# A change to a kernel

A Trainium2 kernel in raw Bass. Each change is traced through the code before it is run; then its result is given, and at the end why.

## The inputs

From the reference program:

~~~python
D_MODEL = 2048
BATCH = 1
SEQ = 256
DEPTH = 2
CHUNK = 64
N_MEM = 256
HEAD_DIM = 64
A_HEADS = 16
A_LEFT_CHUNKS = 8
A_BAND = (A_LEFT_CHUNKS + 1) * CHUNK
REL_CLIP = 128
B_HEADS = 16
B_KV_HEADS = 2
B_GROUP = B_HEADS // B_KV_HEADS
B_WINDOW = 128
B_LEFT_CHUNKS = B_WINDOW // CHUNK - 1
ROPE_THETA = 10000.0
A_W = A_HEADS * HEAD_DIM
B_QW = B_HEADS * HEAD_DIM
B_KW = B_KV_HEADS * HEAD_DIM
ATT_IN = 3 * A_W + B_QW + 2 * B_KW
ATT_OUT = A_W + B_QW
D_RNN = D_MODEL
RNN_BLOCKS = 16
RNN_BLOCK_W = D_RNN // RNN_BLOCKS
RNN_CONV = 4
LRU_C = 8.0
XA_HEADS = 4
XA_HEAD_DIM = 128
XA_W = XA_HEADS * XA_HEAD_DIM
D_FF = 5632
FFN_CONV = 3
EPS = 1e-6
N_ATT = (DEPTH + 1) // 2
N_REC = DEPTH // 2
kernel_name = "hybrid_chunked_relpos_swa_sink_rglru_convffn"
~~~

The reference program's inputs, by name, type and shape:

~~~text
x: float32 [1, 256, 2048]
mem: float32 [1, 256, 2048]
att_norm: float32 [1, 2048]
att_w_in: float32 [1, 2048, 4352]
att_a_qnorm: float32 [1, 64]
att_a_knorm: float32 [1, 64]
att_a_relbias: float32 [1, 16, 257]
att_b_qnorm: float32 [1, 64]
att_b_knorm: float32 [1, 64]
att_b_sinks: float32 [1, 16]
att_w_out: float32 [1, 2048, 2048]
rec_norm: float32 [1, 2048]
rec_w_in: float32 [1, 2048, 4096]
rec_conv_w: float32 [1, 4, 2048]
rec_conv_b: float32 [1, 2048]
rec_gate_a_w: float32 [1, 16, 128, 128]
rec_gate_a_b: float32 [1, 2048]
rec_gate_x_w: float32 [1, 16, 128, 128]
rec_gate_x_b: float32 [1, 2048]
rec_lambda: float32 [1, 2048]
rec_w_out: float32 [1, 2048, 2048]
mem_norm: float32 [2048]
xa_norm: float32 [2, 2048]
xa_wq: float32 [2, 2048, 512]
xa_wkv: float32 [2, 2048, 1024]
xa_qnorm: float32 [2, 128]
xa_knorm: float32 [2, 128]
xa_wo: float32 [2, 512, 2048]
ffn_norm: float32 [2, 2048]
ffn_w_up: float32 [2, 2048, 11264]
ffn_conv_w: float32 [2, 3, 11264]
ffn_conv_b: float32 [2, 11264]
ffn_w_down: float32 [2, 5632, 2048]
~~~

## The kernel

This version passes the check below. Parts that the changes do not touch are left out, as marked.

~~~python
import concourse.bass as bass
from concourse import mybir
from contextlib import ExitStack
import numpy as np
P = 128
D_MODEL, SEQ, N_MEM = 2048, 256, 256
KT = D_MODEL // P
TT = SEQ // P
CHUNK, HEAD_DIM = 64, 64
A_HEADS, B_HEADS, B_KV_HEADS, REL_CLIP = 16, 16, 2, 128
XA_HEADS, XA_DIM = 4, 128
XA_W = XA_HEADS * XA_DIM
A_W = A_HEADS * HEAD_DIM
D_FF = 5632
FT = D_FF // P
# ... lines 16 to 18 left out
SLOTS = 4
UE = 1024
COLS = 512
NEG = -1e30
SQ = 32
TOK_DOWN = FT // 2
X_TURNS = {8: (0, 0), 9: (0, 1), 10: (1, 0), 11: (1, 1)}
U_FULL = KT // 2
# ... lines 27 to 41 left out
HALO, RUN = 4, 4 + CHUNK
UP_ITER = FT // 4
MOVES = 16 * 16
FIRST_UNITS = [(b, u) for u in range(U_FULL - 2) for b in range(2)] + [(b, u) for b in range(2) for u in (U_FULL - 2, U_FULL - 1)]
FIRST_SQUARES = {1: (0,), 2: (1,), 3: (2, 3), 4: (4,), 5: (5, 6), 6: (7,)}
FIRST_ADDS = {5: ((0, 2, 2),), 7: ((4, 6, 2),), 8: ((0, 4, 2),), 9: ((0, 1, 1),)}
# ... lines 48 to 53 stand in the diff
        self.sem, self.n, self.i, self.per, self.at = sem, 0, None, 0, 0
    def mark(self, ins):
        ins.then_inc(self.sem, 1)
        self.n += 1
        return self.n
    def need(self, eng, n):
        eng.wait_ge(self.sem, n if self.i is None else n + self.i * self.per)
    def link(self, eng, ins):
        self.need(eng, self.mark(ins))
    def enter(self, i, per):
        self.i, self.per, self.at = i, per, self.n
# ... lines 65 to 67 left out
def trunk(nc, t):
    F, R = mybir.dt.float32, mybir.dt.float32r
    ALU, ACT, X = mybir.AluOpType, mybir.ActivationFunctionType, mybir.AxisListType.X
    ctx = ExitStack()
    with ctx:
        top = [(nc.sbuf_base + 63) // 64 * 64]
        def at(name, offset, shape, dt=F):
            return nc.alloc_sbuf_tensor_at(name, [P] + shape, dt, offset=offset)
        def size(shape):
            n = 4
            for s in shape:
                n *= s
            return (n + 31) // 32 * 32
# ... lines 81 to 84 left out
        def sem(name):
            return ctx.enter_context(nc.semaphore(name))
        XT = top[0]
        xT = sb("xT", [KT, SEQ])
        XG = top[0]
        xg_hl = sb("xg_hl", [KT, 2, SEQ], R)
        xg_hi, xg_lo = xg_hl[:, :, 0, :], xg_hl[:, :, 1, :]
        raw = sb("raw", [SLOTS, UE])
        w_hi = sb("w_hi", [SLOTS, UE], R)
        w_lo = sb("w_lo", [SLOTS, UE], R)
        AR = top[0]
        a_hl = sb("a_hl", [FT, 2, SEQ], R)
        a_hi, a_lo = a_hl[:, :, 0, :], a_hl[:, :, 1, :]
        y_iter = at("y_iter", AR, [UP_ITER, 4, 2, SEQ])
        y_hl = y_iter[:, :, :, :, :].rearrange("p i k h n -> p (i k) h n")
        R1 = AR + size([KT, 2, SEQ])
        R2 = R1 + size([FT - KT, SEQ])
        FFN = top[0]
        UT, ZT = FFN, FFN + size([4, 4, RUN])
        u_t = sb("u_t", [4, 4, RUN])
        z_t = sb("z_t", [4, 4, RUN])
        y_up = at("y_up", UT, [TT, COLS])
        u_dn = at("u_dn", UT, [TT, 4, 4, SQ])
        z_dn = at("z_dn", ZT, [4, TT, 4, SQ])
        kmem = [at("kmem0", FFN, [XA_HEADS, N_MEM]), sb("kmem1", [XA_HEADS, N_MEM])]
        vmem = [at("vmem0", FFN + 4096, [TT, XA_W]), sb("vmem1", [TT, XA_W])]
# ... lines 111 to 116 stand in the diff
        ones = sb("ones", [P])
        gains = sb("gains", [7, KT])
        fconv = sb("fconv", [FT * 2 * 4])
        rconst = sb("rconst", [KT, 8])
# ... lines 121 to 126 left out
        assert top[0] <= nc.sbuf_usable_end, (top[0], nc.sbuf_usable_end)
        memT = at("memT", FFN, [KT, N_MEM])
# ... lines 129 to 170 left out
        sqrt_t = at("sqrt_t", R1 + 20544, [4, SEQ])
        a_rec = at("a_rec", R2, [4, SEQ])
        u_rec = at("u_rec", R2 + 4096, [4, SEQ])
        g_rec = at("g_rec", R2 + 8192, [4, SEQ])
# ... lines 175 to 180 stand in the diff
        hi_done, lo_done, pe_unit = sem("hi_done"), sem("lo_done"), sem("pe_unit")
        gains_in, table_in, bias_in = sem("gains_in"), sem("table_in"), sem("bias_in")
        half_in, hi_half, ident_in = sem("half_in"), sem("hi_half"), sem("ident_in")
        mem_in = [sem(f"mem_in{j}") for j in range(4)]
# ... lines 185 to 198 left out
        proj_free = sem("proj_free")
# ... lines 200 to 202 left out
        up_out, zt_ready, ut_in, halo_done = sem("up_out"), sem("zt_ready"), sem("ut_in"), sem("halo_done")
        tap_done, mid_done, conv_done, gelu_done = sem("tap_done"), sem("mid_done"), sem("conv_done"), sem("gelu_done")
        g_ready, g_hi, g_lo = sem("g_ready"), sem("g_hi"), sem("g_lo")
# ... lines 206 to 208 left out
        a_ready, sqrt_ready, ix_ready, m_ready = sem("a_ready"), sem("sqrt_ready"), sem("ix_ready"), sem("m_ready")
        u_ready, h_ready, gp_ready = sem("u_ready"), sem("h_ready"), sem("gp_ready")
        ry_ready, ry_hi, ry_lo = sem("ry_ready"), sem("ry_hi"), sem("ry_lo")
        sp_exp, sp_done = sem("sp_exp"), sem("sp_done")
# ... lines 213 to 218 stand in the diff
        for name, n in (("tok", N_TOK), ("mem", N_MEMP), ("out0", N_OUT), ("xq0", N_XQ), ("xo0", N_XO), ("up0", N_UP), ("down0", N_DOWN),
                        ("rec", N_REC), ("out1", N_OUT), ("xq1", N_XQ), ("xo1", N_XO), ("up1", N_UP), ("down1", N_DOWN)):
            first[name] = c
# ... lines 222 to 227 stand in the diff
                        ("xo1", N_BLOCKS), ("down1", N_BLOCKS)):
            fblock[name] = n
            n += k
        cblock = {"rec": 0}
# ... lines 232 to 234 left out
        TOK = ["aq", "aq", "ak", "ak", "bkv", "bq", "bq", "av", "av"]
# ... lines 236 to 256 left out
        def times(k, i, per):
            return k if i is None else k + i * per
        def split_hi(act, c, i=None, per=0):
            s = c % SLOTS
            act.wait_ge(raw_full[s], times(16 * (c // SLOTS + 1), i, 16 * (per // SLOTS)))
            if c >= SLOTS:
                act.wait_ge(pe_unit, times(c - SLOTS + 1, i, per))
            nc.scalar.activation(w_hi[:, s, :], raw[:, s, :], ACT.Copy).then_inc(hi_done, 1)
        def split_lo(dve, c, i=None, per=0):
            s = c % SLOTS
# ... lines 267 to 272 stand in the diff
            for k in range(nk):
                if middle and k == nk // 2:
                    middle()
                w = slice(k * P, (k + 1) * P)
                for q, (a, b) in enumerate(((w_hi, hi), (w_hi, lo), (w_lo, hi))):
                    last = nc.tensor.matmul(ps[:, bank, 0:SEQ], a[:, s, w], b[:, k0 + k, :],
                                            start=start and k == 0 and q == 0, stop=stop and k == nk - 1 and q == 2)
            last.then_inc(pe_unit, 1)
        def pair_part(pe, c, k0, ks, x, bank, start, stop, i=None, per=0, ready=None, done=True):
            s = c % SLOTS
            pe.wait_ge(lo_done, times(c + 1, i, per))
# ... lines 284 to 296 left out
            if done:
                last.then_inc(pe_unit, 1)
        def pair_unit(pe, c, k0, x, bank, start, stop, i=None, per=0, ready=None):
            pair_part(pe, c, k0, range(4), x, bank, start, stop, i, per, ready)
        def sum_part(pe, c, ks, x, bank, ready, done=True):
            s = c % SLOTS
            pe.wait_ge(lo_done, c + 1)
# ... lines 304 to 310 left out
            if done:
                last.then_inc(pe_unit, 1)
        def token_unit(pe, c, k0, nk, hi, lo, bank, start, stop, ready=None, bank_free=None, i=None, per=0):
            s, n = c % SLOTS, UE // nk
            if c == 0:
                pe.wait_ge(hi_half, 1)
            else:
                pe.wait_ge(hi_done, times(c + 1, i, per))
            for k in range(nk):
                if ready:
                    ready(k0 + k)
                if c == 0 and k == 1:
                    pe.wait_ge(hi_done, 1)
                for tt in range(TT):
                    if bank_free and k == 0:
                        bank_free(tt)
                    for q, a in enumerate((hi, lo)):
                        nc.tensor.matmul(ps[:, bank + tt, 0:n], a[:, k0 + k, tt * P:tt * P + P], w_hi[:, s, k * n:k * n + n],
                                         start=start and k == 0 and q == 0, stop=False)
            pe.wait_ge(lo_done, times(c + 1, i, per))
            for k in range(nk):
                for tt in range(TT):
                    last = nc.tensor.matmul(ps[:, bank + tt, 0:n], hi[:, k0 + k, tt * P:tt * P + P], w_lo[:, s, k * n:k * n + n],
                                            start=False, stop=stop and k == nk - 1)
            last.then_inc(pe_unit, 1)
# ... lines 336 to 370 left out
        def bcast_act(act, n):
            act.wait_ge(rbc_ps, BC.index(n) + 1)
            nc.scalar.activation(r_bc[:, :], ps[:, 6, 0:SEQ], ACT.Copy).then_inc(rbc_ready, 1)
        def sum_squares(pool, src, tiles):
            ch = chains["pool"]
# ... lines 376 to 386 left out
        def _(sp):
            def unit(s, c):
                sp.dma_start(raw[:, s, :], t["w_stream"][c, :, :] if isinstance(c, int) else
                             t["w_stream"][bass.ds(c, 1), :, :].rearrange("a p n -> (a p) n")).then_inc(raw_full[s], 16)
            def x_part(j):
                k0, k1 = X_PARTS[j], X_PARTS[j + 1]
                sp.dma_start(xT[:, k0:k1, :], t["x_t"][:, k0:k1, :]).then_inc(x_in[j], 16)
            def tables(some):
                for dst, name in some:
                    sp.dma_start(dst, t[name]).then_inc(table_in if some is TABLES else ident_in, 16)
            half = UE // 2
            sp.dma_start(raw[:, 0, 0:half], t["w_stream"][0, :, 0:half]).then_inc(half_in, 16)
            x_part(0)
            sp.dma_start(raw[:, 0, half:UE], t["w_stream"][0, :, half:UE]).then_inc(raw_full[0], 16)
# ... lines 401 to 407 left out
            for c in range(SLOTS, 4 * SLOTS):
                sp.wait_ge(lo_done, c - SLOTS + 1)
# ... lines 410 to 414 left out
            sp.wait_ge(first_used, 2)
            tables(TABLES)
            def units(c0, c1):
                with sp.Fori(c0 // SLOTS, c1 // SLOTS) as i:
                    for s in range(SLOTS):
                        sp.wait_ge(lo_done, i * SLOTS + (s + 1 - SLOTS))
                        unit(s, i * SLOTS + s)
            x_moved = first["up1"] + 6 * SLOTS
            units(4 * SLOTS, x_moved)
            sp.wait_ge(xz_ready, len(X_TURNS))
            sp.wait_ge(xsq_ready, SQ_BEFORE["xo1"] + N_BLOCKS)
            for b in range(4):
                if b:
                    units(x_moved + (b - 1) * SLOTS, x_moved + b * SLOTS)
# ... lines 429 to 435 stand in the diff
                    sp.dma_start(t["out_t"][n, tt, :, :], x_tok[:, n, tt, :]).then_inc(out_done, 16)
            sp.wait_ge(out_done, 16 * 4 * TT)
        def flat(ap):
            return ap.rearrange("p a n -> p (a n)")
        def tiles_at(buf, first_tile, n, i=None, per=0):
            if i is None:
                return flat(buf[:, first_tile:first_tile + n, :])
            return flat(buf[:, bass.ds(i * per + first_tile, n), :])
        def pair_tiles(buf, first_tile, n, i=None, per=0):
            if i is None or isinstance(i, int):
# ... lines 446 to 462 left out
        AFTER = {"out0": XA0, "xo0": FFN0, "out1": XA1, "xo1": FFN1}
        UNITS = {"out0": U_BLOCK, "out1": U_BLOCK, "xo0": U_XA_OUT, "xo1": U_XA_OUT}
# ... lines 465 to 478 left out
        def _(pe):
            def transposes(nb):
# ... lines 481 to 489 left out
                for ft in range(B_KV_HEADS if kv else 4):
                    for tt in range(TT):
                        src = y_sq[:, tt, ft * P:(ft + 1) * P] if kv else y_tok[:, nb % 2, tt, ft * P:(ft + 1) * P]
# ... lines 493 to 519 left out
            def scores(g):
# ... lines 521 to 527 left out
                for j, tile in ((0, 0), (2, 0), (0, 1), (2, 1), (1, 1), (3, 1), (1, 0), (3, 0)):
                    part = slice((j % 2) * 64, (j % 2) * 64 + 64)
# ... lines 530 to 593 left out
            def out_section(name, ready, scale, base):
                units, c0 = UNITS[name], first[name]
# ... lines 596 to 598 left out
                def blocks(i, qs):
                    for q in qs:
                        pe.wait_ge(proj_free, times(fblock[name] + q + 1, i, 4))
                        for u in range(units):
                            pair_unit(pe, c0 + q * units + u, 4 * u, a_hl, 2 * (q % 2), u == 0, u == units - 1,
                                      i, 4 * units, tile_there)
# ... lines 605 to 622 left out
            def cross_attention(l):
                n, c0 = XA_NORM[l], first[f"xq{l}"]
                def head_scores(h):
                    pe.wait_ge(xq_ready, 4 * l + h + 1)
                    for tt in range(TT):
                        tok = slice(tt * P, (tt + 1) * P)
# ... lines 629 to 631 left out
                    for tt in range(TT):
                        tok = slice(tt * P, (tt + 1) * P)
# ... lines 634 to 654 left out
                pe.wait_ge(proj_free, fblock[f"xo{l}"] + 1)
                for u, (h, half) in enumerate(XQ_ORDER):
                    if h == 2 and half == 0:
                        pe.wait_ge(proj_free, fblock[f"xo{l}"] + 2)
# ... lines 659 to 683 left out
                for pos, (kind, j) in enumerate(WOVEN):
                    if kind == "x" and j >= 2:
                        if j >= 4:
                            pe.wait_ge(proj_free, fblock[f"xo{l}"] + 2 + (0, 2, 4, 5)[j - 4] + 1)
                        out_part(j, range(XA_HEADS))
                    if kind == "u":
                        if j == 0:
                            pe.wait_ge(proj_free, fblock[f"xo{l}"] + 2 + 1 + 1)
# ... lines 692 to 694 left out
            def up_section(l):
                c0 = first[f"up{l}"]
                def body(i):
                    for half in range(1 if i is None else 0, 2):
                        if i is None:
                            pe.wait_ge(proj_free, fblock[f"xo{l}"] + 2 + 3 + 1)
                        else:
                            pe.wait_ge(up_out, times(TT * (2 * l * UP_ITER + half - 1), i, 2 * TT))
                        for u in range(8):
                            token_unit(pe, c0 + 8 * half + u, 2 * u, 2, xg_hi, xg_lo, UP_BANK[half], u == 0, u == 7, None, None, i, U_UP)
                body(None)
                with pe.Fori(1, UP_ITER) as i:
                    body(i)
            def last_section():
                c0 = first["down1"]
# ... lines 710 to 725 stand in the diff
                    tok = slice(tt * P, (tt + 1) * P)
                    for k in range(2):
                        for q, (x, w) in enumerate(((a_hi, w_hi), (a_lo, w_hi), (a_hi, w_lo))):
                            last = nc.tensor.matmul(ps[:, 2 + tt, :], x[:, k0 + k, tok], w[:, s, k * COLS:(k + 1) * COLS],
                                                    start=False, stop=k == 1 and q == 2)
                    last.then_inc(tile_ps, 1)
            def down_section():
                def value_there(k):
                    if k % 4 == 0:
                        pe.wait_ge(g_lo, k // 4 + 1)
                for n in range(4):
                    if n < 2:
                        pe.wait_ge(proj_free, fblock["down0"] + n + 1)
# ... lines 739 to 750 left out
            def rec_section():
                c0, f0 = first["rec"], fblock["rec"]
                def block_units(half, c, i, hook=None, ready=None):
                    for u in range(2 * U_BLOCK):
                        q, k = 2 * half + u // U_BLOCK, 4 * (u % U_BLOCK)
                        if k == 0:
                            pe.wait_ge(proj_free, times(f0 + q + 1, i, 4))
# ... lines 758 to 795 left out
        def _(act):
            ch = chains["act"]
# ... lines 798 to 823 left out
            for c in range(N_TOK):
# ... lines 825 to 828 left out
                if c in EVAC:
# ... lines 830 to 836 left out
                    for tt in range(TT):
                        src, cols = ps[:, 2 * (b % 2) + tt, :], COLS
                        if TOK[b] == "bkv":
                            ch.link(act, A(bv[:, tt, :], src[:, P:2 * P], ACT.Copy, scale=r_tok[:, ATT, tt:tt + 1]))
                            cols = P
# ... lines 842 to 847 left out
                if c in EVAC and b in NORMED:
                    cols = P if TOK[b] == "bkv" else COLS
# ... lines 850 to 855 left out
                for nb, b in enumerate(NORMED):
                    if c == TURN[b] + 1:
                        act.wait_ge(yT_ps, nb + 1)
                        aux = 4 + 2 * (nb % 2)
                        for e in range(1 if TOK[b] == "bkv" else 2):
                            src = ps[:, aux + e, :]
# ... lines 862 to 887 left out
            def exps(g):
# ... lines 889 to 894 left out
                for x in range(8):
                    cols = slice(x * SEQ + (0 if g < 4 else CHUNK), (x + 1) * SEQ) if x < 4 else slice(4 * SEQ + (x - 4) * P, 4 * SEQ + (x - 3) * P)
# ... lines 897 to 934 left out
            def out_section(name):
                units, c0, n = UNITS[name], first[name], AFTER[name]
                def body(i, c0, b0):
                    for pos in range(4 * units):
# ... lines 939 to 943 left out
                        if q is not None:
                            act.wait_ge(xsq_used, times(SQ_BEFORE[name] + b0 + q, i, 4))
                            act.wait_ge(proj_free, times(fblock[name] + b0 + q + 3, i, 4))
                            for m in range(2):
                                k = 2 * (b0 + q) + m
                                dst = xg_hi[:, k, :] if i is None else flat(xg_hi[:, bass.ds(i * 8 + k, 1), :])
                                src = xT[:, k, :] if i is None else flat(xT[:, bass.ds(i * 8 + k, 1), :])
                                A(dst, src, ACT.Copy, scale=column(gains_flat, GAIN[n] * KT + k, i, 8)).then_inc(xg_h, 1)
                            part = 2 * (q % 2)
# ... lines 953 to 1000 left out
            def woven(l):
                c0, n, name = first[f"xo{l}"], (FFN0, FFN1)[l], f"xo{l}"
                for pos, (kind, j) in enumerate(WOVEN):
                    split_hi(act, c0 + pos + SLOTS)
                    if kind == "x":
# ... lines 1006 to 1009 left out
                        part = 2 * (j % 2)
# ... lines 1011 to 1037 left out
            def value_slot(l, i, u):
                if isinstance(i, int) and i == UP_ITER:
                    if u == VALUE_AT:
                        taps(l, i, 1, 1, range(4))
                    if u == VALUE_AT + 2:
                        value_hi(l, i, 1)
                    return
                if u in (VALUE_AT, VALUE_AT + 1):
                    x = 2 * (u - VALUE_AT)
                    taps(l, i, 1, 1, (x, x + 1))
                if u == VALUE_AT + 3:
                    value_hi(l, i, 1)
# ... lines 1050 to 1073 left out
            def rec_step(i, u):
# ... lines 1075 to 1108 left out
                if u == 13:
                    act.wait_ge(ry_ready, times(1, i, 1))
                    A(pair_tiles(a_hi, 0, 4, i, 4), u_rec[:, :, :], ACT.Copy).then_inc(ry_hi, 1)
            def down_tiles(n):
                act.wait_ge(pe_unit, first["down0"] + TOK_DOWN * (n + 1))
                if n:
                    act.wait_ge(proj_free, fblock["down0"] + 2 + n)
                else:
                    act.wait_ge(conv_done, 8 * UP_ITER)
                for tt in range(TT):
                    A(y_up[:, tt, :], ps[:, 2 * (n % 2) + tt, :], ACT.Copy).then_inc(dn_out, 1)
            def x_hi(n):
                act.wait_ge(proj_free, fblock["down0"] + 2 + n + 1)
# ... lines 1122 to 1135 left out
            def rec_section():
# ... lines 1137 to 1145 left out
                def body(i):
                    for u in range(2 * U_FULL):
                        rec_step(i, u)
                        split_hi(act, c0 + U_FULL + u + SLOTS, i, 2 * U_FULL)
# ... lines 1150 to 1152 left out
                for u in range(U_FULL):
                    rec_step(3, u)
                    split_hi(act, c0 + 7 * U_FULL + u + SLOTS)
            out_section("out0")
            cross_attention(0)
            up_section(0)
            down_section()
            rec_section()
# ... lines 1161 to 1170 stand in the diff
            V = nc.vector
            def low(dst, src, gain, hi, count):
                V.scalar_tensor_tensor(dst, src, gain, hi.bitcast(F), ALU.mult, ALU.subtract).then_inc(count, 1)
            def mem_tile(k):
                dve.wait_ge(mem_hi, k + 1)
                low(a_lo[:, k, :], memT[:, k, :], gains[:, GAIN[MEM], k:k + 1], a_hi[:, k, :], mem_lo)
# ... lines 1177 to 1179 left out
            def x_add(at, x, n):
                src = x_sq_first[:, x:x + n, :]
                dve.wait_ge(first_sq, x + n)
                V.tensor_tensor(x_sq_first[:, at:at + n, :], x_sq_first[:, at:at + n, :], src, ALU.add).then_inc(first_used, 1)
# ... lines 1184 to 1190 left out
            def mean_squares(nb, squares, hd):
# ... lines 1192 to 1197 left out
                V.tensor_scalar(ss[:, 0:TT * nh], ss[:, 0:TT * nh], 1.0 / hd, EPS, ALU.mult, ALU.add).then_inc(yvar_ready, 1)
            def by_head(nb, nh, hd):
                return rq[:, nb % 2, 0:TT * nh].rearrange("p (t h) -> p t h", t=TT).unsqueeze(3).to_broadcast([P, TT, nh, hd])
            for c in range(N_TOK):
# ... lines 1202 to 1214 left out
                if c == 9:
                    dve.wait_ge(first_used, 4)
                    V.tensor_tensor(acc[:, :], x_sq_first[:, 0, 0:SEQ], x_sq_first[:, 0, SEQ:2 * SEQ], ALU.add).then_inc(acc_ready, 1)
# ... lines 1218 to 1221 left out
                for nb, b in enumerate(NORMED):
                    hd, kv = HEAD_DIM, TOK[b] == "bkv"
                    cols = P if kv else COLS
# ... lines 1225 to 1228 left out
                    if c == EVAC[b] + 2:
                        dve.wait_ge(yrq_ready, nb + 1)
                        ins = V.tensor_tensor(y4, y4, by_head(nb, nh, hd), ALU.mult)
                        if b < 4:
                            ins.then_inc(yn_ready, 1)
# ... lines 1234 to 1250 left out
            def softplus():
                dve.wait_ge(sp_exp, 1)
                z, s1, s2, p = lam[:, 1, :], lam[:, 2, :], lam[:, 3, :], lam[:, 4, :]
# ... lines 1254 to 1355 left out
            def out_section(name):
                units, c0, n = UNITS[name], first[name], AFTER[name]
                def body(i, c0, b0):
                    if i is not None:
                        ch.enter(i, 4)
                    for pos in range(4 * units):
# ... lines 1362 to 1365 left out
                        if q is not None:
                            dve.wait_ge(pe_unit, times(c + 1, i, 4 * units))
                            x = tiles_at(xT, 2 * (b0 + q), 2, i, 8).rearrange("p (a n) -> p a n", a=2)
                            bank = 4 if name == "out1" and b0 == 0 and q == 2 else 2 * (q % 2)
# ... lines 1370 to 1372 left out
                        if q is not None:
                            dve.wait_ge(proj_free, times(fblock[name] + b0 + q + 3, i, 4))
                            for m in range(2):
                                k = 2 * (b0 + q) + m
                                dve.wait_ge(xg_h, times(XG_BEFORE[n] + k + 1, i, 8))
                                if i is None:
                                    dst, src, hi = xg_lo[:, k, :], xT[:, k, :], xg_hi[:, k, :]
                                else:
                                    dst, src, hi = (flat(z[:, bass.ds(i * 8 + k, 1), :]) for z in (xg_lo, xT, xg_hi))
# ... lines 1382 to 1461 left out
            def up_turn(l, i, half):
# ... lines 1463 to 1465 left out
                for tt in range(TT):
                    dve.wait_ge(up_out, times(TT * b + tt + 1, i, 2 * TT))
                    V.transpose(z_t[:, :, :, HALO:RUN].rearrange("p b k (i t) -> p t (b k) i", t=TT)[:, tt, :, :],
                                y_up[:, tt, :].rearrange("p (c j) -> p c j", j=SQ)).then_inc(zt_ready, 1)
            def conv(l, i, back, half, tiles):
# ... lines 1471 to 1473 left out
                for j, count in ((1, mid_done), (0, conv_done)):
                    for m in tiles:
                        dve.wait_ge(tap_done if j else mid_done, times(4 * b + m + 1, i, 8))
                        y = chunks(y_tile(half, m - 4 * back, i))
                        V.scalar_tensor_tensor(y, u_t[:, :, m, HALO - 2 + j:RUN - 2 + j], column(fconv, 4 * (4 * (1 - half) + m) - 32 * back + j, i, 32),
                                               y, ALU.mult, ALU.add).then_inc(count, 1)
            def product(l, i, back):
                b = l * UP_ITER - back
                dve.wait_ge(conv_done, times(8 * b + 8, i, 8))
                dve.wait_ge(gelu_done, times(b + 1, i, 1))
                gate, value = (pair_tiles(y_hl[:, :, half, :], -4 * back, 4, i, 4) for half in range(2))
                V.tensor_tensor(value, value, gate, ALU.mult).then_inc(g_ready, 1)
            def value_lo(l, i, back):
                dve.wait_ge(g_hi, times(l * UP_ITER - back + 1, i, 1))
                V.tensor_tensor(pair_tiles(a_lo, -4 * back, 4, i, 4), pair_tiles(y_hl[:, :, 1, :], -4 * back, 4, i, 4),
                                pair_tiles(a_hi, -4 * back, 4, i, 4).bitcast(F), ALU.subtract).then_inc(g_lo, 1)
            def value_slot(l, i, u):
                if isinstance(i, int) and i == UP_ITER:
                    if u == VALUE_AT:
                        conv(l, i, 1, 1, range(4))
                    if u == VALUE_AT + 1:
                        product(l, i, 1)
                    if u == VALUE_AT + 2:
                        value_lo(l, i, 1)
                    return
                if u in (VALUE_AT, VALUE_AT + 1):
                    x = 2 * (u - VALUE_AT)
                    conv(l, i, 1, 1, (x, x + 1))
                if u == VALUE_AT + 2:
                    product(l, i, 1)
                if u == VALUE_AT + 4:
                    value_lo(l, i, 1)
            def up_section(l):
# ... lines 1507 to 1525 left out
                with dve.Fori(2, UP_ITER) as i:
                    body(i)
            def x_turn(tt, half):
# ... lines 1529 to 1547 stand in the diff
                    V.tensor_tensor(x, x, ps[:, 2 + tt, :], ALU.add).then_inc(tile_done, 1)
            def rec_block(i, q):
                dve.wait_ge(cross_ready, times(cblock["rec"] + q + 1, i, 4))
                if q in (2, 3) and i is not None:
                    dve.wait_ge(ry_ready, i)
                part = 2 * (q % 2)
                dst = g_rec[:, part:part + 2, :] if q in (2, 3) else c_buf[:, part:part + 2, 3:3 + SEQ]
                V.tensor_tensor(dst, cross[:, :, :], ps[:, part:part + 2, 0:SEQ], ALU.add).then_inc(proj_free, 1)
                if q in (1, 3):
                    dve.wait_ge(proj_free, times(fblock["rec"] + q + 3, i, 4))
                    dst = g_rec[:, :, :] if q == 3 else c_buf[:, :, 3:3 + SEQ]
                    V.tensor_tensor(dst, dst, r_bc[:, :].unsqueeze(1).to_broadcast([P, 4, SEQ]),
                                    ALU.mult).then_inc(g_scaled if q == 3 else c_scaled, 1)
            def rec_taps(i, j):
                for m in range(4):
# ... lines 1563 to 1566 left out
                    V.scalar_tensor_tensor(xr[:, m, :], c_buf[:, m, j:j + SEQ], column(rconst_flat, 8 * m + j, i, 32),
                                           xr[:, m, :], ALU.mult, ALU.add).then_inc(tap_ready if j else xr_ready, 1)
            def rec_scan(i, u):
                a, s, x = flat(a_rec[:, :, :]), flat(sqrt_t[:, :, :]), flat(u_rec[:, :, :])
                if u == 9:
# ... lines 1572 to 1575 left out
                    V.scalar_tensor_tensor(x, a, 1.0, s, ALU.add, ALU.mult).then_inc(m_ready, 1)
# ... lines 1577 to 1589 left out
                if u == 13:
                    dve.wait_ge(ry_hi, times(1, i, 1))
                    V.tensor_tensor(pair_tiles(a_lo, 0, 4, i, 4), u_rec[:, :, :], pair_tiles(a_hi, 0, 4, i, 4).bitcast(F),
                                    ALU.subtract).then_inc(ry_lo, 1)
# ... lines 1594 to 1599 left out
            def down_turn(n):
                if n:
                    dve.wait_ge(du_in, MOVES * n)
                else:
                    dve.wait_ge(ut_in, 2 * UP_ITER * MOVES)
# ... lines 1605 to 1618 left out
            def x_lo(tiles):
# ... lines 1620 to 1673 left out
        def _(pool):
            ch = chains["pool"]
            G = nc.gpsimd
# ... lines 1677 to 1702 left out
            for nb, b in enumerate(NORMED):
# ... lines 1704 to 1712 left out
                if nb == 3:
                    G.engine_nop().then_inc(acc_ready, 1)
# ... lines 1715 to 1722 left out
            def out_section(name):
# ... lines 1724 to 1726 left out
                with pool.Fori(0, N_BLOCKS // 2) as i:
                    ch.enter(i, 2)
                    for q in range(2):
# ... lines 1730 to 1735 left out
                        G.tensor_tensor(total, total, squares[1], ALU.add).then_inc(xsq_used, 1)
                    ch.leave(N_BLOCKS // 2)
                pool.wait_ge(xsq_used, SQ_BEFORE[name] + N_BLOCKS + 1)
                G.engine_nop().then_inc(acc_ready, 1)
                if n not in XA_NORM:
                    stats_pool(pool, n)
            def cross_attention(l):
                stats_pool(pool, XA_NORM[l])
                for h in range(XA_HEADS):
                    pool.wait_ge(xvar_ready, 4 * l + h + 1)
                    G.tensor_tensor(xs[:, 2, h, :], xs[:, 1, h, :], neg_half[:, 0:TT], ALU.pow).then_inc(xrq_ready, 1)
            def halos(l):
                def moves(i, half):
                    pool.wait_ge(zt_ready, times(TT * (2 * l * UP_ITER + half + 1), i, 2 * TT))
# ... lines 1750 to 1754 left out
                def halo(i, half):
                    pool.wait_ge(ut_in, times(MOVES * (2 * l * UP_ITER + half + 1), i, 2 * MOVES))
                    one = ones[:, 0:24].rearrange("p (a k n) -> p a k n", a=3, k=4)
                    G.tensor_tensor(u_t[:, 1:4, :, HALO - 2:HALO], u_t[:, 0:3, :, RUN - 2:RUN], one, ALU.mult).then_inc(halo_done, 1)
# ... lines 1759 to 1762 left out
            def down_section():
                pool.wait_ge(ssq_ps, REC)
                ch.link(pool, G.memset(acc[:, :], 0.0))
                for n in range(4):
# ... lines 1767 to 1769 left out
                            for a in range(4):
                                pool.dma_start(u_dn[SQ * b:SQ * b + SQ, :, a, :, :].rearrange("p t k i -> p t (k i)"),
                                               z_dn[SQ * a:SQ * a + SQ, b, :, :, :].rearrange("p t k i -> p t (k i)")).then_inc(du_in, 16)
                    pool.wait_ge(proj_free, fblock["down0"] + 2 + n + 1)
# ... lines 1774 to 1779 stand in the diff
            def gate_inputs(i):
                pool.wait_ge(i_ready, times(4, i, 4))
                G.tensor_tensor(flat(i_gate[:, :, :]), flat(i_gate[:, :, :]), flat(xr[:, :, :]), ALU.mult).then_inc(ix_ready, 1)
# ... lines 1783 to 1786 left out
            pool.wait_ge(g_lo, UP_ITER)
            pool.dma_start(fconv[:, :], t["fconv1"]).then_inc(fconv_in, 16)
            down_section()
            pool.wait_ge(pe_unit, first["rec"])
# ... lines 1791 to 1793 left out
                pool.wait_ge(gates_ps, i)
                gate_load(i)
                gate_inputs(i)
            out_section("out1")
# ... lines 1798 to 1803 stand in the diff
        return w.reshape(k // (nk * P), nk, P, cols // n, n).transpose(3, 0, 2, 1, 4).reshape(-1, P, nk * n)
    def in_runs(w):
        return w.reshape(w.shape[0], -1, 4, 4, SQ).transpose(0, 1, 3, 2, 4).reshape(w.shape[0], -1)
    def by_squares(w):
        return w.reshape(-1, KT, 4, SQ).transpose(0, 2, 1, 3).reshape(-1, D_MODEL)
    def pairs(w, n, swap=False):
        k, cols = w.shape
        w = w.reshape(k, 2, cols // 2 // n, n)
        if swap:
            w = w[:, ::-1]
        return w.transpose(0, 2, 1, 3).reshape(k, cols)
# ... lines 1815 to 1817 left out
    parts = [qk[[U_FULL * b + u for b, u in FIRST_UNITS]], qk[len(FIRST_UNITS):], blocks(w_in[:, 4 * A_W:], 4, 2 * P),
             blocks(w_in[:, 3 * A_W:4 * A_W], 2, COLS), blocks(w_in[:, 2 * A_W:3 * A_W], 2, COLS),
             blocks(a["xa_wkv"][0], 2, COLS), blocks(a["xa_wkv"][1], 2, COLS), blocks(a["att_w_out"][0], 4, 2 * P)]
    for l in range(2):
        if l:
            parts += [blocks(pairs(a["rec_w_in"][0], COLS, swap=True), 4, 2 * P)]
            wo = blocks(a["rec_w_out"][0], 4, 2 * P)
            parts += [wo[[U_BLOCK * q + u for q, u in OUT1_ORDER]], wo[len(OUT1_ORDER):]]
        xq = blocks(a["xa_wq"][l], 8, P)
        xq = xq[[2 * h + half for h, half in XQ_ORDER]]
        xo, up = blocks(a["xa_wo"][l], 4, 2 * P), blocks(in_runs(pairs(a["ffn_w_up"][l], COLS, swap=True)), 2, COLS)
        woven = np.stack([(xo if kind == "x" else up)[j] for kind, j in WOVEN])
# ... lines 1830 to 1836 stand in the diff
def _by_tile(v):
    v = v.reshape(-1, v.shape[-1] // P, P)
    return v.transpose(2, 1, 0)
def _arrays(inp):
    a = {k: np.asarray(v) for k, v in inp.items()}
# ... lines 1842 to 1889 left out
~~~

## The check

Each version is built for the chip and then run in the instruction-level simulator with its race detector on. The run must end, and the outputs must be finite and agree with the reference within bounds. A version can fail by a data race, a semaphore race, a deadlock, NaN or inf, wrong values, a read of memory that it has not written, or a refusal by the build. The simulator fills memory that was never written with NaN and refuses most reads of bytes that still belong to an earlier tile.

## Change 1, to the kernel above

~~~diff
--- before.py
+++ after.py
@@ -48,6 +48,10 @@
 MEM_SUMS = {1: (0,), 2: (1, 2), 3: (3,)}
 XO_BANK = (0, 4, 2, 6, 0, 2, 0, 2)
 UP_BANK = (4, 6)
+PAIRED = 8
+LAST_ORDER = [[("c", u) for u in range(8, 12)] + [x for j in range(PAIRED) for x in (("s", j), ("c", 12 + j))] + [("c", 20), ("c", 21)],
+              [("c", 8)] + [x for j in range(PAIRED) for x in (("s", j), ("c", 9 + j))] + [("c", u) for u in range(17, 22)]]
+FORMS_AT = {4: 0, 13: 1, 19: 2, 25: 3}
 XQ_ORDER = [(0, 0), (1, 0), (0, 1), (2, 0), (1, 1), (3, 0), (2, 1), (3, 1)]
 class Chain:
     def __init__(self, sem):
@@ -111,6 +115,7 @@
         kmem_tok = [at("kmem_tok0", FFN, [TT, XA_W]), at("kmem_tok1", FFN + 2 * size([4, 4, RUN]), [TT, XA_W])]
         acc = sb("acc", [SEQ])
         rb = at("rb", top[0], [TT, P])
+        u_sum = at("u_sum", top[0], [COLS])
         sq = sb("sq", [SEQ])
         r_bc = sb("r_bc", [SEQ])
         ident = sb("ident", [P])
@@ -175,6 +180,10 @@
         gate_w = at("gate_w", R2 + 12288, [2, 4, P])
         x_turned = at("x_turned", AR + size([FT - 9, 2, SEQ]), [4, TT, KT, SQ])
         x_tok = at("x_tok", XT, [4, TT, COLS])
+        t_raw = at("t_raw", FFN + 2 * size([4, 4, RUN]), [2, UE])
+        s_f = at("s_f", XG, [PAIRED, 4, 2, P])
+        s_hl = at("s_hl", XG, [PAIRED, 4, 2, P], R)
+        a_f = s_f[:, :, :, :, :].rearrange("p a (k t) h n -> p (a k) t h n", t=TT)
         cross = at("cross", AR + size([FT - 1, 2, SEQ]), [2, SEQ])
         ps = ctx.enter_context(nc.psum_tensor("ps", [P, 8, COLS], F))
         raw_full = [sem(f"raw_full{s}") for s in range(SLOTS)]
@@ -213,6 +222,8 @@
         xz_ready, x_tok_in, tile_ps, tile_done = sem("xz_ready"), sem("x_tok_in"), sem("tile_ps"), sem("tile_done")
         dn_out, dz_ready, du_in, dt_ps = sem("dn_out"), sem("dz_ready"), sem("du_in"), sem("dt_ps")
         out_done = sem("out_done")
+        form_made, form_hi, form_lo = sem("form_made"), sem("form_hi"), sem("form_lo")
+        wsum_ready, p1_out, sum_done = sem("wsum_ready"), sem("p1_out"), sem("sum_done")
         chains = {n: Chain(sem(f"{n}_self")) for n in ("act", "dve", "pool")}
         first = {}
         c = 0
@@ -222,6 +233,24 @@
             assert c % SLOTS == 0
             c += n
         N_UNITS = c
+        LAST, SPLITS, RAW_OF = [], [], {}
+        c, n = first["down1"], 0
+        for q in range(2):
+            for kind, u in LAST_ORDER[q]:
+                LAST.append((q, kind, u, first["down1"] + len(SPLITS), n))
+                if kind == "c":
+                    SPLITS += [("w", c), ("w", c + 1)]
+                else:
+                    SPLITS += [("w", c), ("h", c + 1), ("t", n, 0), ("t", n, 1)]
+                    RAW_OF[n] = c
+                    n += 1
+                c += 2
+        assert c == N_UNITS
+        END = first["down1"] + len(SPLITS)
+        SPLIT_OF = {x[1]: first["down1"] + j for j, x in enumerate(SPLITS) if x[0] != "t"}
+        WSUM_SPLIT = {(x[1], x[2]): first["down1"] + j for j, x in enumerate(SPLITS) if x[0] == "t"}
+        SUMS_AT = {WSUM_SPLIT[PAIRED * (q + 1) - 1, 1] + SLOTS + j: (q, j) for q in range(2) for j in range(3)}
+        ADDS_AT = {e + b + SLOTS: (2 * q + b, e + b) for q, kind, u, e, _ in LAST if u == TOK_DOWN - 1 for b in range(2)}
         fblock = {}
         n = 0
         for name, k in (("out0", N_BLOCKS), ("xo0", N_BLOCKS), ("down0", 4), ("rec", 16), ("out1", N_BLOCKS),
@@ -267,6 +296,23 @@
             dve.wait_ge(hi_done, times(c + 1, i, per))
             nc.vector.tensor_tensor(w_lo[:, s, :], raw[:, s, :], w_hi[:, s, :].bitcast(F),
                                     ALU.subtract).then_inc(lo_done, 1)
+        def last_hi(act, e):
+            s, x = e % SLOTS, SPLITS[e - first["down1"]]
+            cols = slice(COLS if x[0] == "h" else 0, UE)
+            if x[0] == "t":
+                act.wait_ge(wsum_ready, 2 * x[1] + x[2] + 1)
+                src = t_raw[:, x[2], :]
+            else:
+                act.wait_ge(raw_full[x[1] % SLOTS], 16 * (x[1] // SLOTS + 1))
+                src = raw[:, x[1] % SLOTS, cols]
+            act.wait_ge(pe_unit, e - SLOTS + 1)
+            nc.scalar.activation(w_hi[:, s, cols], src, ACT.Copy).then_inc(hi_done, 1)
+        def last_lo(dve, e):
+            s, x = e % SLOTS, SPLITS[e - first["down1"]]
+            cols = slice(COLS if x[0] == "h" else 0, UE)
+            src = t_raw[:, x[2], :] if x[0] == "t" else raw[:, x[1] % SLOTS, cols]
+            dve.wait_ge(hi_done, e + 1)
+            nc.vector.tensor_tensor(w_lo[:, s, cols], src, w_hi[:, s, cols].bitcast(F), ALU.subtract).then_inc(lo_done, 1)
         def feature_unit(pe, c, k0, nk, hi, lo, bank, start, stop, middle=None):
             s = c % SLOTS
             pe.wait_ge(lo_done, c + 1)
@@ -429,7 +475,14 @@
                 for a in range(4):
                     sp.dma_start(x_tok[SQ * a:SQ * a + SQ, b, :, :].rearrange("p t n -> p (t n)"),
                                  x_turned[SQ * b:SQ * b + SQ, a, :, :, :].rearrange("p t k j -> p (t k j)")).then_inc(x_tok_in, 16)
-            units(x_moved + 3 * SLOTS, N_UNITS)
+            units(x_moved + 3 * SLOTS, first["down1"])
+            for c in range(first["down1"], N_UNITS):
+                old = c - SLOTS
+                sp.wait_ge(lo_done, SPLIT_OF.get(old, old) + 1)
+                for n, c0 in RAW_OF.items():
+                    if old in (c0, c0 + 1):
+                        sp.wait_ge(wsum_ready, 2 * n + 2)
+                unit(c % SLOTS, c)
             for n in range(4):
                 for tt in range(TT):
                     sp.wait_ge(tile_done, TT * n + tt + 1)
@@ -710,16 +763,53 @@
                 def value_there(k):
                     if k % 4 == 0:
                         pe.wait_ge(g_lo, UP_ITER + k // 4 + 1)
-                for n in range(4):
-                    if n < 2:
-                        pe.wait_ge(proj_free, fblock["down1"] + n + 1)
-                    else:
-                        pe.wait_ge(tile_done, TT * (n - 1))
-                    bank = 2 * (n % 2)
-                    for u in range(TOK_DOWN - (n == 3)):
-                        token_unit(pe, c0 + TOK_DOWN * n + u, 2 * u, 2, a_hi, a_lo, bank, u == 0, u == TOK_DOWN - 1,
-                                   value_there if n == 0 else None)
-                c = N_UNITS - 1
+                def product(e, cols, form, bank, start, stop, done):
+                    x_hi, x_lo = form
+                    s = e % SLOTS
+                    if done is None:
+                        for q, x in enumerate((x_hi, x_lo)):
+                            nc.tensor.matmul(ps[:, bank, :], x, w_hi[:, s, cols], start=start and q == 0, stop=False)
+                        return None
+                    return nc.tensor.matmul(ps[:, bank, :], x_hi, w_lo[:, s, cols], start=False, stop=stop)
+                def paired(u, e, n):
+                    j = n % PAIRED
+                    first_cols, second_cols = slice(0, COLS), slice(COLS, UE)
+                    def a_part(k, tt):
+                        tok = slice(tt * P, (tt + 1) * P)
+                        return a_hi[:, 2 * u + k, tok], a_lo[:, 2 * u + k, tok]
+                    def s_part(f):
+                        return s_hl[:, u, f, 0, :], s_hl[:, u, f, 1, :]
+                    if j % 2 == 0:
+                        pe.wait_ge(form_lo, min(n // 2, PAIRED // 2 - 1) + 1)
+                    if j == 0:
+                        if n:
+                            pe.wait_ge(sum_done, 1)
+                        else:
+                            pe.wait_ge(up_out, TT * 4 * UP_ITER)
+                    work = (((first_cols, a_part(0, 0), 4), (second_cols, a_part(1, 0), 0)),
+                            ((second_cols, s_part(3), 2),),
+                            ((first_cols, s_part(0), 5), (second_cols, s_part(1), 6)),
+                            ((first_cols, s_part(2), 7), (second_cols, a_part(1, 1), 1)))
+                    for x, products in enumerate(work):
+                        pe.wait_ge(hi_done, e + x + 1)
+                        for cols, form, bank in products:
+                            product(e + x, cols, form, bank, j == 0 and bank >= 4, False, None)
+                        pe.wait_ge(lo_done, e + x + 1)
+                        for cols, form, bank in products:
+                            last = product(e + x, cols, form, bank, False, j == PAIRED - 1 and bank >= 4, True)
+                        last.then_inc(pe_unit, 1)
+                pe.wait_ge(proj_free, fblock["down1"] + 2)
+                for q, kind, u, e, n in LAST:
+                    if kind == "s":
+                        paired(u, e, n)
+                        continue
+                    begin, end = u == PAIRED, u == TOK_DOWN - 1
+                    for b in range(2):
+                        if q and b and end:
+                            continue
+                        token_unit(pe, e + b, 2 * u, 2, a_hi, a_lo, 2 * b, begin, end, value_there if q == 0 and b == 0 else None,
+                                   (lambda tt, b=b: pe.wait_ge(tile_done, 2 * b + tt + 1)) if q and begin else None)
+                c = END - 1
                 s, k0 = c % SLOTS, FT - 2
                 pe.wait_ge(lo_done, c + 1)
                 for tt in range(TT):
@@ -1161,10 +1251,22 @@
             out_section("out1")
             cross_attention(1)
             up_section(1)
-            for c in range(first["down1"], N_UNITS - SLOTS):
-                split_hi(act, c + SLOTS)
-                if c < first["down1"] + 9:
-                    value_slot(1, UP_ITER, c - first["down1"])
+            for e in range(first["down1"] + SLOTS, END):
+                pos = e - SLOTS - first["down1"]
+                if e in SUMS_AT and SUMS_AT[e][1] == 0:
+                    q = SUMS_AT[e][0]
+                    act.wait_ge(pe_unit, e - SLOTS + 1)
+                    if q:
+                        act.wait_ge(sum_done, q)
+                    A(u_sum[:, :], ps[:, 4, :], ACT.Copy).then_inc(p1_out, 1)
+                last_hi(act, e)
+                if pos < 9:
+                    value_slot(1, UP_ITER, pos)
+                if pos in FORMS_AT:
+                    b = FORMS_AT[pos]
+                    act.wait_ge(form_made, b + 1)
+                    A(s_hl[:, 2 * b:2 * b + 2, :, 0, :].rearrange("p a f n -> p (a f) n"),
+                      s_f[:, 2 * b:2 * b + 2, :, 1, :].rearrange("p a f n -> p (a f) n"), ACT.Copy).then_inc(form_hi, 1)
         @block.vector
         def _(dve):
             ch = chains["dve"]
@@ -1529,19 +1631,48 @@
                 ks = slice(half * KT // 2, (half + 1) * KT // 2)
                 V.transpose(x_turned[:, :, tt, ks, :].rearrange("p a k j -> p k a j"),
                             xT[:, ks, tt * P:(tt + 1) * P].rearrange("p k (a i) -> p k a i", a=4)).then_inc(xz_ready, 1)
+            def tile_adds(n):
+                for tt in range(TT):
+                    x = x_tok[:, n, tt, :]
+                    V.tensor_tensor(x, x, ps[:, 2 * (n % 2) + tt, :], ALU.add).then_inc(tile_done, 1)
+            def product_sums(q, part):
+                n0, n1 = 2 * q, 2 * q + 1
+                if part == 0:
+                    dve.wait_ge(p1_out, q + 1)
+                    ch.link(dve, V.tensor_tensor(x_tok[:, n0, 0, :], x_tok[:, n0, 0, :], u_sum[:, :], ALU.add))
+                    ch.link(dve, V.tensor_tensor(u_sum[:, :], u_sum[:, :], ps[:, 6, :], ALU.add))
+                    ch.link(dve, V.tensor_tensor(x_tok[:, n1, 0, :], x_tok[:, n1, 0, :], u_sum[:, :], ALU.add))
+                if part == 1:
+                    ch.link(dve, V.tensor_tensor(u_sum[:, :], u_sum[:, :], ps[:, 7, :], ALU.add))
+                    x = x_tok[:, n0:n1 + 1, 1, :]
+                    ch.link(dve, V.tensor_tensor(x, x, u_sum[:, :].unsqueeze(1).to_broadcast([P, 2, COLS]), ALU.add))
+                if part == 2:
+                    x = x_tok[:, n1, :, :]
+                    ins = V.tensor_tensor(x, x, ps[:, 5, :].unsqueeze(1).to_broadcast([P, TT, COLS]), ALU.add)
+                    ins.then_inc(sum_done, 1)
+                    dve.wait_ge(sum_done, q + 1)
             def last_section():
                 c0 = first["down1"]
-                for c in range(c0, N_UNITS):
-                    n, u = (c - c0) // TOK_DOWN, (c - c0) % TOK_DOWN
-                    if u == 0 and n:
-                        dve.wait_ge(pe_unit, c)
-                        for tt in range(TT):
-                            x = x_tok[:, n - 1, tt, :]
-                            V.tensor_tensor(x, x, ps[:, 2 * (n - 1) % 4 + tt, :], ALU.add).then_inc(tile_done, 1)
-                    if c + SLOTS < N_UNITS:
-                        split_lo(dve, c + SLOTS)
-                    if c < c0 + 9:
-                        value_slot(1, UP_ITER, u)
+                for e in range(c0 + SLOTS, END + SLOTS):
+                    pos = e - SLOTS - c0
+                    if e in SUMS_AT:
+                        q, part = SUMS_AT[e]
+                        dve.wait_ge(pe_unit, WSUM_SPLIT[PAIRED * (q + 1) - 1, 1] + 1)
+                        product_sums(q, part)
+                    if e in ADDS_AT and ADDS_AT[e][0] < 3:
+                        n, done = ADDS_AT[e]
+                        dve.wait_ge(pe_unit, done + 1)
+                        tile_adds(n)
+                    if e < END:
+                        last_lo(dve, e)
+                    if pos < 9:
+                        value_slot(1, UP_ITER, pos)
+                    if pos in FORMS_AT:
+                        b = FORMS_AT[pos]
+                        dve.wait_ge(form_hi, b + 1)
+                        V.tensor_tensor(s_hl[:, 2 * b:2 * b + 2, :, 1, :].rearrange("p a f n -> p (a f) n"),
+                                        s_f[:, 2 * b:2 * b + 2, :, 1, :].rearrange("p a f n -> p (a f) n"),
+                                        s_hl[:, 2 * b:2 * b + 2, :, 0, :].rearrange("p a f n -> p (a f) n").bitcast(F), ALU.subtract).then_inc(form_lo, 1)
                 for tt in range(TT):
                     dve.wait_ge(tile_ps, tt + 1)
                     x = x_tok[:, 3, tt, :]
@@ -1774,6 +1905,39 @@
                     sum_squares(pool, xT, range(4 * n, 4 * n + 4))
                 G.engine_nop().then_inc(acc_ready, 1)
                 stats_pool(pool, REC)
+            def forms(b):
+                if b == 0:
+                    pool.wait_ge(pe_unit, first["down1"])
+                    pool.wait_ge(g_lo, UP_ITER + PAIRED // 2)
+                ch.link(pool, G.tensor_tensor(a_f[:, 4 * b:4 * b + 4, :, 0, :],
+                                              a_hi[:, 4 * b:4 * b + 4, :].rearrange("p k (t n) -> p k t n", t=TT).bitcast(F),
+                                              a_lo[:, 4 * b:4 * b + 4, :].rearrange("p k (t n) -> p k t n", t=TT).bitcast(F), ALU.add))
+                a11, a21, a12, a22 = (s_f[:, 2 * b:2 * b + 2, f, 0, :] for f in range(4))
+                s1, s2, s3, s4 = (s_f[:, 2 * b:2 * b + 2, f, 1, :] for f in range(4))
+                ch.link(pool, G.tensor_tensor(s1, a21, a22, ALU.add))
+                ch.link(pool, G.tensor_tensor(s2, s1, a11, ALU.subtract))
+                G.tensor_tensor(s3, a11, a21, ALU.subtract)
+                G.tensor_tensor(s4, a12, s2, ALU.subtract).then_inc(form_made, 1)
+            def weight_sums(n):
+                c = RAW_OF[n]
+                (b11, b21), (b12, b22) = ((raw[:, x % SLOTS, 0:COLS], raw[:, x % SLOTS, COLS:UE]) for x in (c, c + 1))
+                (t1, t2), (t3, t4) = ((t_raw[:, h, 0:COLS], t_raw[:, h, COLS:UE]) for h in range(2))
+                for x in (c, c + 1):
+                    pool.wait_ge(raw_full[x % SLOTS], 16 * (x // SLOTS + 1))
+                if n:
+                    pool.wait_ge(lo_done, WSUM_SPLIT[n - 1, 0] + 1)
+                ch.link(pool, G.tensor_tensor(t1, b12, b11, ALU.subtract))
+                G.tensor_tensor(t2, b22, t1, ALU.subtract).then_inc(wsum_ready, 1)
+                if n:
+                    pool.wait_ge(lo_done, WSUM_SPLIT[n - 1, 1] + 1)
+                G.tensor_tensor(t3, b22, b12, ALU.subtract)
+                pool.wait_ge(wsum_ready, 2 * n + 1)
+                G.tensor_tensor(t4, b21, t2, ALU.subtract).then_inc(wsum_ready, 1)
+            def last_section():
+                for n in RAW_OF:
+                    if n < PAIRED // 2:
+                        forms(n)
+                    weight_sums(n)
             def gate_load(i):
                 src = t["gate_w"][:, 0, :, :, :] if i is None else t["gate_w"][:, bass.ds(i, 1), :, :, :].rearrange("p q w m n -> p (q w) m n")
                 pool.dma_start(gate_w[:, :, :, :], src).then_inc(gate_w_in, 16)
@@ -1798,6 +1962,7 @@
             cross_attention(1)
             out_section("xo1")
             halos(1)
+            last_section()
 def _stream(inp):
     def blocks(w, nk, n):
         k, cols = w.shape
@@ -1830,7 +1995,10 @@
         parts += [xq, woven, up[len(WOVEN) - N_XO:]]
         down = a["ffn_w_down"][l]
         down = by_squares(down) if l else np.concatenate([in_runs(down[:, :3 * COLS]), down[:, 3 * COLS:]], 1)
-        parts += [blocks(down, 2, COLS)]
+        down = blocks(down, 2, COLS)
+        if l:
+            down = down[[TOK_DOWN * (2 * q + b) + u for q in range(2) for _, u in LAST_ORDER[q] for b in range(2)]]
+        parts += [down]
     return np.ascontiguousarray(np.concatenate(parts, 0))
 def _feature_major(x):
     return np.ascontiguousarray(x.T.reshape(-1, P, x.shape[0]).transpose(1, 0, 2))
~~~

### Trace

**1. Hunks in order.**
- Constants: `PAIRED`, `LAST_ORDER`, `FORMS_AT`.
- Aliases: `u_sum` (2048 B at `sq`), `t_raw` (8192 B at FFN + 2·4352), `s_f`/`s_hl` (32768 B at XG), the view `a_f`.
- Six semaphores: `form_made`, `form_hi`, `form_lo`, `wsum_ready`, `p1_out`, `sum_done`.
- Tables: `LAST`, `SPLITS`, `SPLIT_OF`, `WSUM_SPLIT`, `SUMS_AT`, `ADDS_AT`.
- `last_hi`/`last_lo`: split slot `e%4`, raw slot `c%4`.
- SP: unrolled loads for down1.
- PE: `paired` on banks 0, 1, 2 and 4 to 7; reordered `token_unit` calls.
- ACT, DVE and Pool: new last sections. Host: `down` reordered.

**2. Tables, counted from `first["down1"]` = 0.** Each `LAST_ORDER[q]` has 14 "c" and 8 "s" entries, covering u = 8..21 and 0..7: 44 raw units and 28 + 32 = 60 splits per q. Thus `c == N_UNITS` holds at 88 and END is 120. For q=0, s_j starts at split 8 + 6j, so s7 takes 50..53 and c21 takes 58, 59. For q=1, c8 takes 60, 61, s_j starts at 62 + 6j, s7 takes 104..107 and c21 takes 118, 119. `SUMS_AT` is 57..59 and 111..113; `ADDS_AT` is 62, 63, 122, 123. DVE runs e to 123 and skips tile 3 by `ADDS_AT[e][0] < 3`. The host index `TOK_DOWN * (2 * q + b) + u` matches block-major `blocks` output, b innermost, as the raw pairs expect.

**3. Is the algebra right?** Raw c holds B11, B21; raw c+1 holds B12, B22. `weight_sums` makes T1 = B12−B11, T2 = B22−T1, T3 = B22−B12, T4 = B21−T2. `forms` makes S1 = A21+A22, S2 = S1−A11, S3 = A11−A21, S4 = A12−S2. In `a_f`, f = 2k+t, so f = 0..3 is A11, A21, A12, A22, as named.

PE puts A11·B11 in bank 4, A12·B21 in 0, S4·B22 in 2, S1·T1 in 5, S2·T2 in 6, S3·T3 in 7, A22·T4 in 1. `product_sums` gives C11 += P1, C12 += P1+P6+P5, C21 += P1+P6+P7, C22 += P1+P6+P7+P5. T4 is negated against the usual form, and it is added. This is the Winograd identity, signs included.

**4. Accumulation bits.** Banks 0 to 3 start with `begin`, u == 8, the first entry of each q, before any s. Banks 4 to 7 start at j == 0 on the first hi product only. The Trainium skill's PSUM page says a first matmul clears its bank's bits and later ones add; no second start falls inside either group. The final unit at END−1 uses `start=False` on banks 2 and 3, already started.

**5. PSUM reuse.** At n=0, PE waits `up_out, TT * 4 * UP_ITER`, every evacuation of banks 4 to 7. At n=8 it waits `sum_done, 1`. That comes after DVE's reads of 6, 7 and 5, and DVE began only after `p1_out`, which follows ACT's read of bank 4. ACT's read at e=57 waits `pe_unit` 54, the end of s7; DVE waits the same count. For q=1, banks 0 to 3 wait `tile_done` 1, 2, 3, 4 through `bank_free`. Tile adds wait splits 58 and 59 finished. No overlap on a bank.

**6. Aliases.** `xg_hl` is 16·2·256·4 = 32768 B, exactly `s_f`; Pool writes only after `pe_wait`-style `pool.wait_ge(pe_unit, first["down1"])`, so up1's reads are finished. `t_raw` covers FFN+8704..16896, which is `kmem1` and `vmem1` (4096 each), finished with cross attention 1 before that same count; `acc` begins after it. `u_sum` covers `sq` and `r_bc`, 1024 each. Both serve normalisations that feed matmuls before down1, and Pool's last throwaway product in `sq[:, 0:1]`, in `halos(1)`, comes before `form_made` 1, which ACT waits for at e=8, while `u_sum` is first written at split 57. Each new read uses the name its writer used: `s_f` h=1 from Pool, `s_hl` from ACT and DVE.

**7. Forms.** The full A goes to h=0, S to h=1. S1 and S2 are linked; S3 has no increment, and S4 increments `form_made`. Can ACT see S3 unfinished? The skill says the GpSimd queue is strict FIFO per core, and completion needs all eight cores, so S4 complete implies S3 complete. ACT then overwrites h=0, whose A readers are finished. DVE subtracts in place in h=1 after `form_hi`; the addresses are identical, not shifted. Inputs need `g_lo, UP_ITER + PAIRED // 2`: 4 iterations, 16 k tiles, all four blocks. The add has three free dimensions, as `halo` already has on Pool, and touches no PSUM.

**8. `t_raw` and raw lifetimes.** T1/T2 of n wait `lo_done` of split (n−1, 0), T3/T4 of (n−1, 1); `last_lo` follows `last_hi`, so both readers are finished. T1→T2 is linked, and T4 waits `wsum_ready` 2n+1 for T2. T3 precedes T4's increment on the same FIFO. SP refills raw only after the mapped `lo_done`, and also `wsum_ready` 2n+2 for both c and c+1. Raw 12 replaces raw 8: it waits `lo_done` 9 and `wsum_ready` 2. The "h" split writes only columns 512..1023 and `paired` reads only `second_cols` there.

**9. Cycles.** Splits 0..3 are still made by the up section, and they are raw 0..3. At e=8 ACT does `last_hi(8)`, then waits `form_made` 1, which needs only up1's `pe_unit`, earlier g_lo and Pool's halos. DVE's `form_lo` 1 follows, and PE at split 8 waits it. At e=10 ACT waits `wsum_ready`, needing raw 8, 9, whose refills wait splits 4, 5. `forms(1)` comes before `weight_sums(1)`; e=16 needs the sums and e=17 `form_made` 2, both available. e=23 and e=29 go likewise, and PE needs those blocks at 20, 32 and 44, after e=17, 23 and 29.

Around the turn: DVE at 57 waits `pe_unit` 54 and `p1_out` 1, both reachable with splits up to 56 made. At 62 it waits split 58, already split; PE's unit 60 then gets `tile_done`. At 111 the same holds with `sum_done` 1 long met. No cycle.

**10. Removed block.** The old `proj_free` waits become one wait for +2, the stronger. The old `tile_done` waits return in `bank_free`. `value_slot` still runs at positions 0..8 on both engines after the split. PE's `value_there` covers u=8 (k=16, g_lo +5) to u=20 (k=40, +11). The `x_tok_in` wait is not printed; the first `x_tok` access is now at e=57, after all value slots.

**11. DVE sums.** Each dependent add is linked, and the last waits `sum_done` before `tile_adds`. Every operation has at most one PSUM input. ACT's second `u_sum` write waits `sum_done, q`. The output DMA's `tile_done` counts stay in order 0, 1, 2, 3.

**12. Weighing.** No fault is found. The extra float32 sums and the hi/lo splits cost only a few roundings. The riskiest new access is Pool reading raw slots that SP refills, closed by `sp.wait_ge(wsum_ready, 2 * n + 2)`. Residual risk lies in left-out uses of `r_bc` or `kmem1`, and in the unincremented S3 and T3. The forecast is that the check passes.

Verdict before the run: it passes the check (chance of passing: 83 in 100).

### Result

The version passed the check. It also gave the right result on a Trainium2 chip.

## Why change 1 passed

A near version read memory that it had not written, or went out of bounds:

~~~text
RuntimeError: Attempt to read data for sbuf tensor s_f_135 (id: 92) accessed memory that's potentially conflicting with
  - a_f_134 (line 79, 
~~~

From that version to this one:

~~~diff
--- before.py
+++ after.py
@@ -182,7 +182,7 @@
         x_tok = at("x_tok", XT, [4, TT, COLS])
         t_raw = at("t_raw", FFN + 2 * size([4, 4, RUN]), [2, UE])
-        a_f = at("a_f", XG, [2 * PAIRED, TT, 2, P])
         s_f = at("s_f", XG, [PAIRED, 4, 2, P])
         s_hl = at("s_hl", XG, [PAIRED, 4, 2, P], R)
+        a_f = s_f[:, :, :, :, :].rearrange("p a (k t) h n -> p (a k) t h n", t=TT)
         cross = at("cross", AR + size([FT - 1, 2, SEQ]), [2, SEQ])
         ps = ctx.enter_context(nc.psum_tensor("ps", [P, 8, COLS], F))
@@ -1639,6 +1639,6 @@
                 n0, n1 = 2 * q, 2 * q + 1
                 if part == 0:
-                    ch.link(dve, V.tensor_tensor(x_tok[:, n0, 0, :], x_tok[:, n0, 0, :], ps[:, 4, :], ALU.add))
                     dve.wait_ge(p1_out, q + 1)
+                    ch.link(dve, V.tensor_tensor(x_tok[:, n0, 0, :], x_tok[:, n0, 0, :], u_sum[:, :], ALU.add))
                     ch.link(dve, V.tensor_tensor(u_sum[:, :], u_sum[:, :], ps[:, 6, :], ALU.add))
                     ch.link(dve, V.tensor_tensor(x_tok[:, n1, 0, :], x_tok[:, n1, 0, :], u_sum[:, :], ALU.add))
~~~

The easiest place to break is the 32768 bytes at XG. In `forms`, Pool writes the full A through `a_f[:, 4 * b:4 * b + 4, :, 0, :]` and then reads it as `a11, a21, a12, a22` through `s_f`. The kept line is `a_f = s_f[:, :, :, :, :].rearrange("p a (k t) h n -> p (a k) t h n", t=TT)`: one tensor, with f = 2k+t.

The near version declared `a_f = at("a_f", XG, ...)`, a second tensor on those bytes. Its message says a read of `s_f_135` conflicts with `a_f_134`; the first such read is likely `G.tensor_tensor(s1, a21, a22, ALU.add)`. The add was linked, so order was not at fault. The rule, from the message and the check's text, is that the simulator refuses most reads, under one tensor's name, of bytes last written under another's. The later aliases obey it: `s_hl` h=0 is written by ACT and h=1 by DVE before PE reads them.

The other difference, DVE reading `ps[:, 4, :]` before `p1_out`, could meet ACT's read of bank 4. The Trainium skill's PSUM page counts read against read as a collision. That message does not name it; not run here.

The trace in hindsight. The forecast was right. Step 6 decided it with "Each new read uses the name its writer used", though it listed only h=1 and `s_hl`. It did not say that `a_f`, the writer of h=0, is a view of `s_f`, which is what the near version lacked. Recounted: splits 50..53 and 104..107 for s7, END 120, 32768 bytes, the Winograd signs, PE's form needs at 20, 32 and 44. Step 10 rested on a left-out `x_tok_in` wait, and step 6 on left-out uses of `r_bc` and `kmem1`; the pass settles these for the simulator, and the chip run gave the right result.

To carry over. When a change lays a differently shaped buffer over another in raw Bass, check that each read goes through the tensor that last wrote those bytes; a rearranged view of one tensor satisfies this, reading them through a second allocation at the same offset does not.
